# A change to a kernel

A Trainium2 kernel in Tile. Each change is traced through the code before it is run; then its result is given, and at the end why.

## The inputs

From the reference program:

~~~python
D_MODEL = 1024
BATCH = 1
SEQ = 512
DEPTH = 2
MEM_LEN = 256
GRID_W = 64
CHUNK = 128
Q_BLOCK = 128
EPS = 1e-6
GM_GROUPS = 4
GM_GROUP_DIM = 128
GM_WIDTH = GM_GROUPS * GM_GROUP_DIM
HEAD_DIM = 64
N_Q_HEADS = 8
N_KV_HEADS = 2
Q_PER_KV = N_Q_HEADS // N_KV_HEADS
ATT_WIDTH = N_Q_HEADS * HEAD_DIM
KV_WIDTH = N_KV_HEADS * HEAD_DIM
ROPE_THETA = 10000.0
MIX_WIDTH = GM_WIDTH + ATT_WIDTH
IN_WIDTH = 2 * GM_WIDTH + ATT_WIDTH + 2 * KV_WIDTH
SPLITS = (GM_WIDTH, 2 * GM_WIDTH, 2 * GM_WIDTH + ATT_WIDTH, 2 * GM_WIDTH + ATT_WIDTH + KV_WIDTH)
X_HEADS = 4
X_HEAD_DIM = D_MODEL // X_HEADS
N_EXPERTS = 16
EC_FACTOR = 2
EXPERT_FF = 1024
kernel_name = 'hybrid_gmlp_gqa_ec_encoder'
_drawn_inputs = setup_inputs
def setup_inputs(seed: int = 0) -> dict:
    key = jax.random.key(seed)
    ks = jax.random.split(key, 24)
    def nrm(k, shape, scale):
        return jax.random.normal(k, shape, jnp.float32) * scale
    def gain(k, shape):
        return 1.0 + 0.05 * jax.random.normal(k, shape, jnp.float32)
    L, D = DEPTH, D_MODEL
    return {
        'x': nrm(ks[0], (BATCH, SEQ, D), 1.0),
        'mem': nrm(ks[1], (BATCH, MEM_LEN, D), 1.0),
        'mix_norm_g': gain(ks[2], (L, D)),
        'w_in': nrm(ks[3], (L, D, IN_WIDTH), D ** -0.5),
        'gm_v_norm_g': gain(ks[4], (L, GM_WIDTH)),
        'gm_w_s': nrm(ks[5], (L, GM_GROUPS, CHUNK, CHUNK), CHUNK ** -0.5),
        'gm_b_s': gain(ks[6], (L, GM_GROUPS, CHUNK)),
        'q_norm_g': gain(ks[7], (L, HEAD_DIM)),
        'k_norm_g': gain(ks[8], (L, HEAD_DIM)),
        'branch_norm_g': gain(ks[9], (L, 2, GM_WIDTH)),
        'w_out': nrm(ks[10], (L, MIX_WIDTH, D), MIX_WIDTH ** -0.5),
        'xattn_norm_g': gain(ks[11], (L, D)),
        'mem_norm_g': gain(ks[12], (D,)),
        'xattn_w_q': nrm(ks[13], (L, D, D), D ** -0.5),
        'xattn_w_kv': nrm(ks[14], (L, D, 2 * D), D ** -0.5),
        'xattn_w_o': nrm(ks[15], (L, D, D), D ** -0.5),
        'ffn_norm_g': gain(ks[16], (L, D)),
        'w_router': nrm(ks[17], (L, D, N_EXPERTS), D ** -0.5),
        'w_gate': nrm(ks[18], (L, N_EXPERTS, D, EXPERT_FF), D ** -0.5),
        'w_up': nrm(ks[19], (L, N_EXPERTS, D, EXPERT_FF), D ** -0.5),
        'w_down': nrm(ks[20], (L, N_EXPERTS, EXPERT_FF, D), EXPERT_FF ** -0.5),
        'final_norm_g': gain(ks[21], (D,)),
    }
def setup_inputs(seed=0):
    import zlib
    import numpy as np
    out = dict(_drawn_inputs(seed))
    spreads = {}
    factors = {'xattn_norm_g': 5.971, 'mem_norm_g': 5.861, 'ffn_norm_g': 2.703}
    for name, (base, spread) in spreads.items():
        noise = np.random.default_rng([zlib.crc32(name.encode()), seed]).standard_normal(out[name].shape)
        drawn = base * np.exp(spread * noise) if base else spread * noise
        out[name] = jnp.asarray(drawn.astype(out[name].dtype))
    for name, factor in factors.items():
        out[name] = (out[name] * factor).astype(out[name].dtype)
    return out
~~~

## The kernel

This version passes the check below. Parts that the changes do not touch are left out, as marked.

~~~python
from collections import deque
import functools
import itertools
import math
from contextlib import ExitStack
import numpy as np
import concourse.bass as bass
import concourse.mybir as mybir
F32 = mybir.dt.float32
F32R = mybir.dt.float32r
I32 = mybir.dt.int32
BF16 = mybir.dt.bfloat16
# ... lines 13 to 15 left out
PSUM = bass.MemoryType.PSUM
P = 128
D = 1024
S = 512
L = 2
M = 256
TT = S // P
KD = D // P
NE = 16
# ... lines 25 to 28 left out
class Packed:
    def __init__(self):
        self.specs, self.used = [], 0
    def piece(self, ap, name, lead, k0, kw, c0, cw, experts=None, inner=False):
        ne = 1 if experts is None else len(experts)
        n = P * ne * kw * cw
        at = self.used
        self.used += n
        self.specs.append((at, name, lead, k0, kw, c0, cw, experts, inner))
        v = ap[at:at + n].rearrange("(p n) -> p n", p=P)
        if experts is None:
# ... lines 40 to 43 left out
    def filled(self, g):
        out = np.empty(self.used, np.float32)
        for at, name, lead, k0, kw, c0, cw, experts, inner in self.specs:
            w = g[name][lead[0]]
            if experts is None:
                for i in lead[1:]:
                    w = w[i]
                b = w[k0 * P:(k0 + kw) * P, c0:c0 + cw].reshape(kw, P, cw).transpose(1, 0, 2)
            else:
                b = np.stack([w[e][k0 * P:(k0 + kw) * P, c0:c0 + cw].reshape(kw, P, cw) for e in experts])
                b = b.transpose(2, 1, 0, 3) if inner else b.transpose(2, 0, 1, 3)
            out[at:at + b.size] = b.reshape(-1)
        return out
class InOrder:
    def __init__(self, tc):
        self.tc, self.strict, self.last = tc, False, None
    def __call__(self, ins):
        if self.strict and self.last is not None:
            self.tc.add_manual_dep(ins.ins, self.last.ins.name, mybir.DependencyInfo(
                mybir.DependencyClass.NoSync, mybir.DependencyReason.DATA), reason="in order")
        self.last = ins
        return ins
def build(tc, a, out, packed):
    nc = tc.nc
    te = InOrder(tc)
    es = ExitStack()
    ent = es.enter_context
    def pool(stack, name, bufs=1, **kw):
        return stack.enter_context(tc.tile_pool(name=name, bufs=bufs, reuse_waits="tile", **kw))
    base = pool(es, "base")
    wk = pool(es, "wk", 2)
    pair = pool(es, "pair", 2)
    RD, RM = 3, 14
    kvp = pool(es, "kvp", 2, side="right")
    KV_FROM = 2
# ... lines 79 to 84 stand in the diff
    def bank2():
        turn[0] ^= 1
        return bank("ms"[turn[0]])
    def slot(shape, dt, nm, hold=False):
# ... lines 89 to 95 stand in the diff
        return t
    def piece(w, k0, kw, c0, cw, experts=None, inner=False):
        return packed.piece(a["packed"], w[0], w[1:], k0, kw, c0, cw, experts, inner)
    latest = [None]
    def split_ps(p, hi, lo, col=None):
        if col is None:
            first = nc.scalar.activation(hi, p, AF.Copy)
            nc.vector.tensor_tensor(lo, p, hi.bitcast(F32), op=ALU.subtract)
        else:
            first = nc.scalar.activation(hi, p, AF.Copy, scale=col)
            nc.vector.scalar_tensor_tensor(lo, p, col, hi.bitcast(F32), op0=ALU.mult, op1=ALU.subtract)
        latest[0] = first
        return first
    def mm3(o, lh, ll, rh, rl, start, stop):
        te(nc.tensor.matmul(o, lh, rh, start=start, stop=False))
        te(nc.tensor.matmul(o, lh, rl, start=False, stop=False))
        te(nc.tensor.matmul(o, ll, rh, start=False, stop=stop))
    def sumsq(dst, src, n):
        j = wk.tile([P, 512], BF16, name="junk", bufs=1)
        return nc.scalar.activation(j[:, 0:n], src, AF.Square, accum_out=dst)
    def rstd_from(dst, ssq, n, more=None):
        sh = list(ssq.shape)
        w = max(math.prod(sh[1:]), TT)
        if len(sh) == 2:
            v, t = (wk.tile([P, w], F32, name=nm, tag=f"{nm}{w}")[:, 0:sh[1]] for nm in ("nv", "nt"))
        else:
            v, t = (wk.tile(sh, F32, name=nm, tag=f"{nm}{w}") for nm in ("nv", "nt"))
        vec = nc.vector
        if more is None:
            vec.tensor_scalar(v, ssq, n * EPS, None, op0=ALU.add)
        else:
            vec.scalar_tensor_tensor(v, ssq, n * EPS, more, op0=ALU.add, op1=ALU.add)
        y = dst.bitcast(I32)
        vec.tensor_scalar(y, v.bitcast(I32), 1, None, op0=ALU.arith_shift_right)
        vec.tensor_scalar(y, y, -1, 0x5F3759DF, op0=ALU.mult, op1=ALU.add)
        vec.tensor_tensor(t, dst, dst, op=ALU.mult)
        vec.tensor_tensor(t, t, v, op=ALU.mult)
        vec.scalar_tensor_tensor(t, t, -10 / 3, t, op0=ALU.add, op1=ALU.mult)
        vec.scalar_tensor_tensor(dst, t, 5.0, dst, op0=ALU.add, op1=ALU.mult)
        c = 3 / 8 * n ** 0.5
        vec.scalar_tensor_tensor(t, dst, -9 / 128 * c, dst, op0=ALU.mult, op1=ALU.mult)
        vec.tensor_tensor(t, t, v, op=ALU.mult)
        return vec.scalar_tensor_tensor(dst, t, 1.5 * c, dst, op0=ALU.add, op1=ALU.mult)
    pe = [None]
    def warm(n, after):
        p = bank("acc")
        for _ in range(n):
            nosync(te(nc.tensor.matmul(p[:, 0:P], ident, ident, start=True, stop=True)), after, "fills a wait")
    def x_stats():
        return (wk.tile([P, 2, TT], F32, name="ssq_x", tag="ssq_x"), wk.tile([P, TT], F32, name="r_x", tag="r_x"))
    def half_sumsq(ssq, t, half, src=None):
        return sumsq(ssq[:, half, t:t + 1], (x if src is None else src)[:, t, half * 512:(half + 1) * 512], 512)
    def tsl(t):
        return slice(t * P, (t + 1) * P)
    def nosync(after, before, why):
        tc.add_manual_dep(after.ins, before.ins.name,
                          mybir.DependencyInfo(mybir.DependencyClass.NoSync, mybir.DependencyReason.DATA), reason=why)
    WARM = (10, ((4, 4, 3, 2), (2, 2, 2, 1)), 2)
    x = base.tile([P, TT, D], F32, name="x")
    xin = a["x"].rearrange("(t p) d -> p t d", p=P)
    nc.sync.dma_start(x[:, 0], xin[:, 0])
    ident = base.tile([P, P], F32, name="ident")
    nc.scalar.dma_start(ident, a["cst"][:, 0:P])
    cols = base.tile([P, 80], F32, name="cols")
    nc.scalar.dma_start(cols, a["cols"])
    rkc = base.tile([P, P + 1], F32, name="rkc")
    earlier, slots = rkc[:, 0:P], rkc[:, P:]
    wrt = base.tile([P, KD, L * NE], F32, name="wrt")
    sel = base.tile([P, L, NE], F32, name="sel")
    ones = base.tile([P, 1], F32, name="ones")
    nc.vector.memset(ones, 1.0)
    ones_b = base.tile([P, 64], BF16, name="ones_b")
    nc.vector.memset(ones_b, 1.0)
    idle = pair.tile([P, P], F32, name="idle", tag="x")
    nc.gpsimd.memset(idle, 0.0)
    rm0 = wk.tile([P, 1], F32, name="m", bufs=4)
    nc.scalar.copy(rm0, ones)
    p = bank("acc")
    for _ in range(8):
        te(nc.tensor.matmul(p[:, 0:P], idle, idle, start=True, stop=True))
    C_MIX, C_XAT, C_FFN, C_BR, C_MEM, C_BS = 0, 16, 32, 48, 64, 72
    def col(base_, l, k):
        return cols[:, base_ + l * 8 + k:base_ + l * 8 + k + 1]
    def x_transposed(hs, t, halves=(0, 1), tag=None):
        for half in halves:
            p = bank(tag) if tag else bank2()
            for kk in range(4):
                k = half * 4 + kk
                te(nc.tensor.transpose(p[:, tsl(kk)], x[:, t, tsl(k)], ident))
            p3 = p.rearrange("p (k s) -> p k s", k=4)
            last = split_ps(p3, hs[half][0][:, :, tsl(t)], hs[half][1][:, :, tsl(t)])
        return last
    aT_turn, aTp = [0], [None]
    def aT_pair(nm):
        aT_turn[0] ^= 1
        pl, tag = (pair, "x") if aT_turn[0] else (aTp[0], "aT")
        return tuple(pl.tile([P, 4, S], F32R, name=nm + i, tag=tag) for i in "hl")
    def stream(wp, src, c0, width, gain=None):
        kp = 2048 // width
        w, r0, nk = src
        for k0 in range(0, nk, kp):
            wt = load(piece(w, r0 + k0, kp, c0, width), kp, width)
            yield from split_w(wp, wt, k0, gain)
    def split_w(wp, wt, k0, gain=None):
        kp, width = wt.shape[1], wt.shape[2]
        n = 512 // width
        for s0 in range(0, kp, n):
            hi = wp.tile([P, n, width], F32R, name="wh", tag="wh")
            lo = wp.tile([P, n, width], F32R, name="wl", tag="wl")
# ... lines 205 to 208 left out
    def tok_group(wp, tag, aT, src, c0, width, evac, gain=None, post=None, mids=(), by=None, parts=None):
# ... lines 210 to 212 left out
        def mm(part, t):
            for k, wh, wl in part:
                h, lo = aT[k // 4]
                mm3(banks[t][:, 0:width], h[:, k % 4, tsl(t)], lo[:, k % 4, tsl(t)], wh, wl, k == 0, k == nk - 1)
        held = []
# ... lines 218 to 241 left out
    def kv_tiles():
        while "k" in order:
            order.remove("k")
        return kvp.tile([P, KD, M], F32, name="KT", tag="k"), kvp.tile([P, 2, D], F32, name="V", tag="k")
# ... lines 246 to 310 left out
    for l in range(L):
# ... lines 312 to 316 left out
        ring[0] = pool(s2, f"ringd{l}", RD, side="right")
        atp = pool(s2, f"atp{l}", 2)
        s1 = ExitStack()
        at = pool(s1, f"at{l}")
# ... lines 321 to 336 left out
        rows = at.tile([P, 768], F32, name="rows")
# ... lines 338 to 382 left out
        def kv_mm(half, t):
            if not parts[half]:
                kv_split(half)
            for k, wh, wl in parts[half]:
                h, lo = hT[half]
# ... lines 388 to 391 left out
        for i in range(len(seq) + lag):
            if i < len(todo):
                weights = latest[0]
                last = x_transposed(hT, todo[i][1], (todo[i][0],), "acc")
# ... lines 396 to 399 left out
        for half, t in todo:
# ... lines 401 to 409 left out
        HALF = (slice(0, 64), slice(64, P))
# ... lines 411 to 416 left out
        def k_stack(i):
            if i == 0:
                kp.append(pair_transposed(kd, 0))
            p, own, other = kp[0], HALF[i], HALF[1 - i]
# ... lines 421 to 439 left out
        def q_stack(h):
            p = pair_transposed(qd, h)
            both = []
            for i in range(2):
                own, other = HALF[i], HALF[1 - i]
# ... lines 445 to 458 left out
            pt = at.tile([P, S], F32, name="P", bufs=7)
# ... lines 460 to 491 left out
        def v_parts(n=KD):
            for (k, wh, wl), in itertools.islice(v_stream, n):
                for t in range(TT):
                    h, lo = hT[k // 4]
# ... lines 496 to 561 left out
        if l == 0:
# ... lines 563 to 568 left out
            KT, V = kv_tiles()
# ... lines 570 to 592 left out
        def q_group(n):
            ac = [bank("acc") for _ in range(4)]
            for part in stream(wp, (("xattn_w_q", l), 0, KD), n * 512, 512, (C_XAT, l)):
                for k, wh, wl in part:
                    h, lo = hT[k // 4]
# ... lines 598 to 601 left out
        def scores(hp):
            Ps, kk = [], []
            for i in range(2):
                h = 2 * hp + i
                hi = xb.tile([P, 2, M], F32R, name="kh", bufs=2)
                lo = xb.tile([P, 2, M], F32R, name="kl", bufs=2)
# ... lines 608 to 620 left out
                pt = xb.tile([P, 2, M], F32, name="P", bufs=8)
# ... lines 622 to 632 left out
        def p_turned(hp, i):
# ... lines 634 to 637 left out
            for mt in range(2):
# ... lines 639 to 641 left out
                ph, pl = pp[:, 2 * mt], pp[:, 2 * mt + 1]
# ... lines 643 to 645 left out
        def attended(hp, i, PT, banks):
            h = 2 * hp + i
            Vh = xb.tile([P, 2, M], F32R, name="Vh", tag="kh" if l == 0 else "Vh", bufs=2 if l == 0 else 1)
            Vl = xb.tile([P, 2, M], F32R, name="Vl", tag="kl" if l == 0 else "Vl", bufs=2 if l == 0 else 1)
            split_ps(V[:, :, h * M:(h + 1) * M], Vh, Vl)
            for c in range(2):
                o = banks()
                for mt in range(2):
                    mm3(o, Vh[:, mt, tsl(c)], Vl[:, mt, tsl(c)], PT[mt][0], PT[mt][1], mt == 0, mt == 1)
# ... lines 655 to 657 left out
        early = [p_turned(0, i) for i in range(2)] if l > 0 else []
        q_group(1)
        P1 = scores(1)
        wo0 = kvp.tile([P, 4, 512], F32, name="w", tag="k")
        w_o = (("xattn_w_o", l), 0, KD)
# ... lines 663 to 666 left out
        for hp in range(2):
            oT.append(aT_pair("o"))
            for i in range(2):
                if hp == 0 or l == 0:
                    attended(hp, i, early[i] if early else p_turned(hp, i), lambda: bank("acc"))
# ... lines 672 to 682 left out
        if l > 0:
            turned = {}
            mids = []
            for i in range(2):
                mids.append(lambda i=i: turned.update({i: p_turned(1, i)}))
                mids.append(lambda i=i: attended(1, i, turned[i], bank2))
            first_o(mids)
        s3.close()
        s2.close()
        rst = ExitStack()
        xk = pool(rst, f"xk{l}", 2, side="right")
        ring[0] = pool(rst, f"ringm{l}", RM, side="right")
        order.extend(["w"] * 7 + ["k"] + ["w"] * (RM - 8) + ["k", "w"])
# ... lines 696 to 698 left out
        plg, pl = bank("s"), bank("s")
        pl = pl[:, 0:2 * TT * NE].rearrange("p (h t e) -> p h t e", h=2, t=TT)
        lgA = wk.tile([P, TT, NE], F32, name="lgA", bufs=1)
        xt2 = pool(dense, f"x2t{l}", 2)
        x2t = {}
        def x2_transposed(t, half):
            x2t[t, half] = xt2.tile([P, 4, P], F32, name="x2t")
            nq = 2 if half and t == TT - 1 else 1
            w = 4 // nq
            for q in range(nq):
                p = bank("m" if nq == 1 else "acc")
                for kk in range(w):
                    te(nc.tensor.transpose(p[:, tsl(kk)], x[:, t, tsl(half * 4 + q * w + kk)], ident))
                c0 = half * 512 + q * w * P
                if nq == 2:
                    dst = wk.tile([P, 1], F32, name="m", bufs=4) if q == 0 else ssq[:, 1, t:t + 1]
                    j = wk.tile([P, 512], BF16, name="junk", bufs=1)[:, 0:w * P]
                    xq = x[:, t, c0:c0 + w * P]
                    nc.vector.scalar_tensor_tensor(j, xq, 1.0, xq, op0=ALU.mult, op1=ALU.mult, accum_out=dst)
                    if q == 0:
                        nc.vector.tensor_tensor(ssq[:, 0, t:t + 1], ssq[:, 0, t:t + 1], dst, op=ALU.add)
                else:
                    half_sumsq(ssq, t, half)
                (nc.vector.tensor_copy if q else nc.scalar.copy)(
                    x2t[t, half][:, q * w:(q + 1) * w], p[:, 0:w * P].rearrange("p (k s) -> p k s", k=w))
        lgp = {}
        def x2_logits(t, half):
            for kk in range(4):
                pe[0] = te(nc.tensor.matmul(plg[kk * 32:(kk + 1) * 32, tsl(t)], wrt[:, half * 4 + kk], x2t[t, half][:, kk],
                                         start=True, stop=True))
            if half == 1:
                lgp[t] = (xt2.tile([P, P], F32, name="lgp", bufs=1) if t < TT - 1 else
                          xt2.tile([P, 4, P], F32, name="lg3", tag="x2t")[:, 0])
                nc.scalar.copy(lgp[t], plg[:, tsl(t)])
            elif t == TT - 1:
                lgp[0] = xt2.tile([P, 4, P], F32, name="lg0", tag="x2t")
                nc.scalar.copy(lgp[0], plg.rearrange("p (t s) -> p t s", t=TT))
        def x2_summed(t, half):
            pe[0] = te(nc.tensor.matmul(pl[:, half, t], lgp[t] if half else lgp[0][:, t], sel[:, l], start=True, stop=True))
        def half0_summed():
            for t in range(TT):
                x2_summed(t, 0)
            nc.scalar.copy(lgA, pl[:, 0])
        def x2_done(t):
            x2_transposed(t, 1)
            if t > 1:
                x2_summed(t - 2, 1)
            if t > 0:
                x2_logits(t - 1, 1)
        xk0 = []
        def split_first(i):
            hi, lo = (xk.tile([P, 2, M], F32R, name=nm, tag=nm) for nm in ("xkh", "xkl"))
            nc.scalar.activation(hi, x[:, 2 * i:2 * i + 2, 0:M], AF.Copy)
            nc.gpsimd.tensor_tensor(lo, x[:, 2 * i:2 * i + 2, 0:M], hi.bitcast(F32), op=ALU.subtract)
            xk0.append((hi, lo))
        mids = [(0, 0), (0, 1), (1, 0), (0, 2), (1, 1), (0, 3), (1, 2), (1, 3)]
# ... lines 755 to 760 stand in the diff
        dense.close()
        wps.close()
        mo = ExitStack()
        ex1 = pool(mo, f"ex{l}")
        mp = pool(mo, f"mo{l}")
        lg = mp.tile([P, TT, NE], F32, name="lg", tag="hs0")
        sm = wk.tile([P, TT], F32, name="sm")
        aff = mp.tile([P, TT, NE + 2], F32, name="aff")
        def bc(v):
            return v[:, :, None].broadcast_to([P, TT, NE])
        last = rstd_from(rx, ssq[:, 0], D, ssq[:, 1])
        nosync(nc.vector.tensor_tensor(lg, pl[:, 1], lgA, op=ALU.add), last, "ready later")
        nc.vector.tensor_reduce(sm, lg, axis=AX.X, op=ALU.max)
        nc.vector.tensor_tensor(lg, lg, bc(sm), op=ALU.subtract)
        nc.vector.tensor_tensor(lg, lg, bc(rx), op=ALU.mult)
        nc.scalar.activation(lg, lg, AF.Exp)
        nc.vector.tensor_reduce(sm, lg, axis=AX.X, op=ALU.add)
# ... lines 778 to 783 stand in the diff
            n = 2 if pr == 0 else 1
            for e in range(2):
                for h in range(n):
                    p, w = bank2(), TT // n
                    for t in range(h * w, (h + 1) * w):
                        pe[0] = te(nc.tensor.transpose(p[:, tsl(t - h * w)],
                                                    aff[:, t, 2 * pr + e:2 * pr + e + 1].broadcast_to([P, P]), ident))
                    (nc.vector.tensor_copy if h and e == 0 else nc.scalar.copy)(
                        ab[e][:, h * w * P:(h + 1) * w * P], p[:, 0:w * P])
            return ab
        last_xg = [None]
        def rank_first():
            warm(WARM[0], pe[0])
            rs_ = [bank2() for _ in range(2)]
            for r in rs_:
                pe[0] = te(nc.tensor.matmul(r[:, 0:TT], ident, earlier[:, 0:1].broadcast_to([P, TT]), start=True, stop=False))
            ab = rank_rows(0)
            p = bank2()
            pe[0] = te(nc.tensor.transpose(p[:, 0:P], slots.broadcast_to([P, P]), ident))
            number = mp.tile([P, CAP], F32, name="number", tag="xT")
            nc.scalar.copy(number, p[:, 0:CAP])
            scratch = ex1.tile([P, 8 * S], BF16, name="cmp", tag="e")
            oG = mp.tile([P, TT, P], F32R, name="oG", tag="oS", bufs=2)
            def one_hot(e):
                es = slice(e * CAP, (e + 1) * CAP)
                return nc.vector.tensor_tensor(oG[:, :, es], number[:, None, :].broadcast_to([P, TT, CAP]),
                                               rs_[e][:, 0:TT][:, :, None].broadcast_to([P, TT, CAP]), op=ALU.is_equal)
            def counted(e, c, k, cols, stop=False):
                pe[0] = te(nc.tensor.matmul(rs_[e][:, k:k + 1], c[:, cols], ones_b[:, 0:1], start=False, stop=stop))
            for e in range(2):
                behind = []
                for j in range(TT):
                    i = (e * TT + j) % 6 * (S + P)
                    c = scratch[:, i:i + S + P]
                    own = aff[:, j, e:e + 1]
                    w = (j + 1) * P
                    nc.vector.tensor_scalar(c[:, 0:w], ab[e][:, 0:w], own, None, op0=ALU.is_lt)
                    if w < S:
                        nc.gpsimd.tensor_scalar(c[:, w:S], ab[e][:, w:S], own, None, op0=ALU.is_le)
                    nc.vector.scalar_tensor_tensor(c[:, S:], ab[e][:, tsl(j)], own, earlier,
                                                   op0=ALU.is_equal, op1=ALU.mult)
                    warm(WARM[1][e][j], pe[0])
                    for f in behind:
                        f()
                    behind = [functools.partial(counted, e, c, t, tsl(t)) for t in range(j + 1, TT)]
                    for t in range(j + 1):
                        counted(e, c, t, tsl(t))
                    counted(e, c, j, slice(S, S + P), j == TT - 1)
                    if (e, j) == (1, 1):
                        one_hot(0)
            last = one_hot(1)
            return oG, last
        def slots_turned(pr, oG):
            oSs[pr] = mp.tile([P, S], F32R, name="oS", bufs=2)
            p = bank2()
            for t in range(TT):
                te(nc.tensor.transpose(p[:, tsl(t)], oG[:, t].bitcast(F32), ident))
            nc.scalar.copy(oSs[pr], p)
        def rank_compare(pr, e, ab):
            res = []
            for j in range(TT):
                if j % 2 == 0:
                    two = xk.tile([P, 2, S], BF16, name="cmp", tag=("xkh", "xkl")[j // 2])
                c = two[:, j % 2]
                own = aff[:, j, 2 * pr + e:2 * pr + e + 1]
                tie = wk.tile([P, 512], BF16, name="junk", bufs=1)[:, 0:P]
                nc.vector.scalar_tensor_tensor(tie, ab[e][:, tsl(j)], own, earlier, op0=ALU.is_equal, op1=ALU.mult)
                nc.vector.scalar_tensor_tensor(c[:, tsl(j)], ab[e][:, tsl(j)], own, tie, op0=ALU.is_lt, op1=ALU.add)
                if j > 0:
                    nc.vector.tensor_scalar(c[:, 0:j * P], ab[e][:, 0:j * P], own, None, op0=ALU.is_lt)
                if j + 1 < TT:
                    nc.vector.tensor_scalar(c[:, (j + 1) * P:], ab[e][:, (j + 1) * P:], own, None, op0=ALU.is_le)
                res.append(c)
            return res
        def rank_count(pr, cs):
            p = bank2()
            for j in range(TT):
                for e in range(2):
                    te(nc.tensor.matmul(p[e * 64:(e + 1) * 64], ones_b, cs[e][j], start=j == 0, stop=j == TT - 1))
            oSs[pr] = mp.tile([P, S], F32R, name="oS", bufs=2)
            nc.vector.tensor_scalar(oSs[pr], p, slots, None, op0=ALU.is_equal)
        wg_, wu_, wd_ = ("w_gate", l), ("w_up", l), ("w_down", l)
# ... lines 866 to 875 stand in the diff
            return t
        def second_load(src, k0, c0):
            order.rotate(-1)
            t = again.pop(0)
            for i in range(2):
                k1 = k0 + 2 * i
                nc.sync.dma_start(t[:, i], piece(src, k1, 2, c0, 512))
            return t.rearrange("p i k c -> p (i k) c")
        again = []
        def both_load(src, ee, k0, c0, cw, kw):
            t = slot([P, 2, kw, cw], F32, "w")
            nc.sync.dma_start(t, piece(src, k0, kw, c0, cw, ee))
# ... lines 888 to 931 stand in the diff
                    split_tokens(c)
                p, w = bank2(), M + 4 if c == 3 else M
                for t in range(TT):
                    xkh, xkl = split[c][t // 2]
                    te(nc.tensor.matmul(p[:, 0:w], oG[:, t], xkh[:, t % 2], start=t == 0, stop=False))
# ... lines 937 to 969 stand in the diff
        if l + 1 < L:
            kv = {}
            def kv_start():
                kv["out"] = kv_tiles()
                kv["mT"] = [slot([P, KD, M], F32R, "mT", True) for _ in range(2)]
                kv["hi"], kv["lo"] = (slot([P, KD, M], F32R, "wkv", True) for _ in range(2))
                kv["mem"] = load(mem_src, 2, D)
            def kv_load(u):
                kv["w"] = load(piece(("xattn_w_kv", l + 1), 0, KD, u * M, M), KD, M)
            def kv_split(k0):
                for k in range(k0, k0 + 4, 2):
                    split_ps(kv["w"][:, k:k + 2], kv["hi"][:, k:k + 2], kv["lo"][:, k:k + 2])
            def kv_products(u):
                mh, ml = kv["mT"]
                ac = [bank("acc") for _ in range(2)]
                for k in range(KD):
                    wh, wl = kv["hi"][:, k], kv["lo"][:, k]
                    for c in range(2):
                        if u < 4:
                            mm3(ac[c][:, 0:M], wh[:, tsl(c)], wl[:, tsl(c)], mh[:, k], ml[:, k], k == 0, k == KD - 1)
                        else:
                            mm3(ac[c][:, 0:M], mh[:, k, tsl(c)], ml[:, k, tsl(c)], wh, wl, k == 0, k == KD - 1)
                if u == 7:
                    order.extend("w" * 4)
                for c in range(2):
                    dst = kv["out"][0][:, 2 * u + c] if u < 4 else kv["out"][1][:, c, (u - 4) * M:(u - 3) * M]
                    nc.scalar.copy(dst, ac[c][:, 0:M])
            step0 = 8 * KV_FROM
            planned(step0, kv_start)
            planned(step0 + 1, lambda: mem_scaled(kv["mem"], nc.gpsimd))
            for k2 in range(KD // 2):
                planned(step0 + 2 + k2, lambda k2: mem_turned(kv["mem"], kv["mT"], k2), k2)
            for u in range(8):
                planned(step0 + 4 + 4 * u, kv_load, u)
                planned(step0 + 5 + 4 * u, kv_split, 0)
# ... lines 1005 to 1022 stand in the diff
                todo[0].insert(min(1, len(todo[0])), lambda: rr.extend(rank_rows(q)))
                d = 1 if pr == 0 else 0
# ... lines 1025 to 1036 stand in the diff
            hTs = [None, None]
            def hidden(n, ga, ua):
                hs = mp.tile([P, 512], F32, name="hs", tag=f"hs{n}")
                nc.scalar.activation(hs, ga, AF.Silu, scale=rs1)
                nc.vector.scalar_tensor_tensor(hs, ua, rs1, hs, op0=ALU.mult, op1=ALU.mult)
                return hs
            def hidden_transposed(n, hs):
                p = bank2()
                for j in range(4):
                    te(nc.tensor.transpose(p[:, tsl(j)], hs[:, tsl(j)], ident))
# ... lines 1047 to 1053 stand in the diff
                    for t in range(TT):
                        o = bank2()[:, 0:cw]
                        te(nc.tensor.matmul(o, oSs[pr][:, tsl(t)], yh, start=True, stop=False))
                        te(nc.tensor.matmul(o, oSs[pr][:, tsl(t)], yl, start=False, stop=True))
                        xs_ = x[:, t, c0:c0 + cw]
                        nc.vector.tensor_tensor(xs_, o, xs_, op=ALU.add)
                        if final is not None:
                            final.added(c0, cw, t)
                    if c0 + cw == D:
                        oSs.pop(pr)
                return add
            def weights(part, acc, lhs):
                for k, ws in part:
                    for e in range(2):
                        te(nc.tensor.matmul(acc[e * 64:(e + 1) * 64], lhs(k)[:, e * 64:(e + 1) * 64], ws[e],
                                  start=k == 0, stop=k == KD - 1))
            hss = []
            for n in range(2):
                acc = [bank("acc") for _ in range(2)]
                for k0 in (0, 4):
                    if pr == 0:
                        loads = [(gi, k1, first_load(src, k1, n * 512))
                                 for k1 in (k0, k0 + 2) for gi, src in enumerate((wg_, wu_))]
                        parts = [(gi, [(k1 + i, [w[:, i, e] for e in range(2)]) for i in range(2)]) for gi, k1, w in loads]
                    else:
                        pairs = [[wload(src, e, k0, n * 512) for src in (wg_, wu_)] for e in ee]
                        parts = [(gi, [(k0 + i, [pairs[e][gi][:, i] for e in range(2)]) for i in range(4)])
                                 for gi in range(2)]
                    for i, (gi, part) in enumerate(parts):
                        if pr == 0 and n == 0 and i % 2 == 0:
                            if k0 + i == 0:
                                step(0, 1)
                            elif k0 + i < 6:
                                step(k0 // 4 + 2)
                        weights(part, acc[gi], lambda k: xT[:, k])
                    if n == 1 and k0 == 0:
                        hidden_transposed(0, hss[0])
# ... lines 1091 to 1100 stand in the diff
            if last:
                twos = tuple((k0, 2) for k0 in range(0, KD, 2))
                parts = [(0, 512, twos), (512, 256, twos), (768, 256, ((0, 4), *twos[2:]))]
            else:
                parts = [(c0, 512, ((0, 4), (4, 4))) for c0 in (0, 512)]
            final = Final() if last and l + 1 == L else None
            add = None
            for n, (c0, cw, chunks) in enumerate(parts):
                y = bank("acc")[:, 0:cw]
                for k0, kw in chunks:
                    if last:
                        wd = both_load(wd_, ee, k0, c0, cw, kw)
                    else:
                        wd = [second_load((*wd_, ee[e]), k0, c0) if pr == 0 and n == 1 and k0 == 0 else
                              wload(wd_, ee[e], k0, c0, cw, kw) for e in range(2)]
                    weights([(k, [wd[e][:, k - k0] for e in range(2)]) for k in range(k0, k0 + kw)], y,
                            lambda k: hTs[k // 4][:, k % 4])
                    if n == 0 and k0 + kw == 4:
                        hidden_transposed(1, hss[1])
                    if n > 0 and k0 + kw == 4:
                        add()
                    if last and l + 1 < L and n == 1 and k0 == 4:
                        for t in range(TT):
                            x_transposed(hT_next, t, (0,))
                            half_sumsq(x_next[0], t, 0)
                    if not last:
                        between(4 + 2 * n + k0 // 4)
                if final is not None and n + 1 == len(parts):
                    final.load_gain()
                add = scatter(c0, cw, y)
            if last:
# ... lines 1132 to 1145 stand in the diff
        rst.close()
        if l + 1 < L:
            KT, V = kv["out"]
    es.close()
_BIG = ("w_in", "w_out", "xattn_w_q", "xattn_w_kv", "xattn_w_o", "w_gate", "w_up", "w_down")
def host_arrays(inp):
    f = np.float32
    g = {k: np.asarray(v) for k, v in inp.items()}
    arr = {}
    arr["x"] = np.ascontiguousarray(g["x"].reshape(S, D))
    arr["mem"] = np.ascontiguousarray(g["mem"].reshape(M, D))
    def cols(v):
        return v.reshape(-1, P).T
    arr["cols"] = np.ascontiguousarray(np.concatenate(
        [cols(g["mix_norm_g"]), cols(g["xattn_norm_g"]), cols(g["ffn_norm_g"]), cols(g["branch_norm_g"]),
         cols(g["mem_norm_g"]), cols(g["gm_b_s"])], axis=1))
    qk = []
    for l in range(L):
        for v in (g["q_norm_g"][l], g["k_norm_g"][l]):
            qk += [v, v.reshape(32, 2)[:, ::-1].reshape(64)]
    row = np.stack([np.concatenate([g["gm_v_norm_g"][l]] + qk[4 * l:4 * l + 4]) for l in range(L)])
    arr["rows"] = np.ascontiguousarray(np.broadcast_to(row, (P,) + row.shape))
    arr["fg"] = np.ascontiguousarray(np.broadcast_to(g["final_norm_g"], (P, D)))
    arr["wsT"] = np.ascontiguousarray(g["gm_w_s"].transpose(3, 0, 1, 2).reshape(P, L * 4, P))
    arr["wrt"] = np.ascontiguousarray(g["w_router"].reshape(L, KD, P, NE).transpose(2, 1, 0, 3).reshape(P, KD, L * NE))
    arr["sel"] = np.ascontiguousarray(np.tile(np.eye(32, dtype=f), (4, 1)).reshape(P, L, NE))
    t = np.arange(S)
    fr = np.exp((-math.log(10000.0) * np.arange(16, dtype=f) / f(16)).astype(f)).astype(f)
    ang = np.concatenate([(t // 64).astype(f)[:, None] * fr, (t % 64).astype(f)[:, None] * fr], axis=1)
    c, s = np.cos(ang).astype(f), np.sin(ang).astype(f)
    c2 = np.repeat(c, 2, axis=1)
    s2 = np.stack([-s, s], axis=-1).reshape(S, 64)
    rope = np.stack([c2, s2]).reshape(2, TT, P, 64).transpose(2, 0, 1, 3)
    arr["rope"] = np.ascontiguousarray(rope.astype(f))
    arr["cst"] = np.concatenate([np.eye(P, dtype=f), np.triu(np.ones((P, P), f), 1),
                                 (np.arange(P, dtype=f) % CAP)[:, None]], axis=1)
    return arr
def kernel(**inputs):
# ... lines 1184 to 1188 left out
    a = {k: nc.dram_tensor("i_" + k, v.shape, mybir.dt.from_np(v.dtype), kind="ExternalInput").ap()
# ... lines 1190 to 1192 left out
    a["packed"] = nc.dram_tensor("i_packed", (total,), F32, kind="ExternalInput").ap()
    packed = Packed()
    out = nc.dram_tensor("o_x", (S, D), F32, kind="ExternalOutput").ap()
# ... lines 1196 to 1200 left out
    return r.results[0]["o_x"].reshape(1, S, D)
~~~

## The check

Each version is built for the chip and then run in the instruction-level simulator with its race detector on. The run must end, and the outputs must be finite and agree with the reference within bounds. A version can fail by a data race, a semaphore race, a deadlock, NaN or inf, wrong values, a read of memory that it has not written, or a refusal by the build. The simulator fills memory that was never written with NaN and refuses most reads of bytes that still belong to an earlier tile. Tile gives a tile its slot at its first write; tiles of one tag take their slots in the order in which the code first writes them, while other ready work may be reordered; a deadlock over slots is found when the kernel is built. The race detector takes semaphore waits and drains, with what follows from them, as order. Queue order serves between TensorE's matmuls and transposes, except in the row-tile case below; on another engine it does not order a compute instruction's write after an earlier compute instruction's read, whatever the distance. It also counts as data races, when nothing orders them, two engines on one PSUM bank and 32-partition quadrant, reads included; two matmuls from different row tiles of one tiling mode into one bank and quadrant; and two Pool instructions in which different Q7 cores both read or both write the same 16 partitions, the cores being counted from each operand's start partition. A wait on an engine's compute instruction covers its earlier compute instructions. Most reads of SBUF or PSUM bytes last written under another tensor's name are refused, padding included.

## Change 1, to the kernel above

~~~diff
--- before.py
+++ after.py
@@ -79,6 +79,8 @@
     ring, more = [None], [None, None]
     order = deque()
     ps = ent(tc.tile_pool(name="ps", bufs=4, space=PSUM))
+    rows_p = ent(tc.tile_pool(name="rows", bufs=1, space=bass.MemoryType.DRAM))
+    W = D + NE + 2
     def bank(tag):
         return ps.tile([P, 512], F32, name=tag, tag=tag, bufs=4 if tag == "acc" else 2)
     turn = [0]
@@ -89,7 +91,8 @@
         kind = order.popleft() if order else "w"
         if order and not hold and kind != "y":
             order.append(kind)
-        return {"w": ring[0], "k": kvp, "e": more[0], "y": more[1]}[kind].tile(shape, dt, name=nm, tag=kind)
+        pl, tag = {"w": (ring[0], "w"), "k": (kvp, "k"), "e": (more[0], "e"), "y": (more[1], "y"), "x": (pair, "x")}[kind]
+        return pl.tile(shape, dt, name=nm, tag=tag)
     def load(src, b, c):
         t = slot([P, b, c], F32, "w")
         nc.sync.dma_start(t, src)
@@ -755,6 +758,9 @@
         tok_group(wp, "acc", oT, w_o, 512, 512, o_evac(1), post=x2_done,
                   mids=[functools.partial((x2_transposed, x2_logits)[f], t, 0) for f, t in mids] + [half0_summed] +
                        [functools.partial(split_first, i) for i in range(2)])
+        rows_d = rows_p.tile([S, W], F32, name=f"rows{l}")
+        for t in range(TT):
+            nc.scalar.dma_start(rows_d[tsl(t), 0:D], x[:, t])
         x2_logits(TT - 1, 1)
         x2_summed(TT - 2, 1)
         x2_summed(TT - 1, 1)
@@ -778,6 +784,7 @@
         nc.vector.reciprocal(sm, sm)
         nc.vector.tensor_tensor(aff[:, :, 0:NE], lg, bc(sm), op=ALU.mult)
         nc.gpsimd.tensor_copy(aff[:, :, NE:], rx[:, :, None].broadcast_to([P, TT, 2]))
+        nc.gpsimd.dma_start(rows_d.rearrange("(t p) w -> p t w", p=P)[:, :, D:], aff)
         oSs = {}
         def rank_rows(pr):
             ab = [mp.tile([P, S], F32, name="ab", tag=f"hs{e}") for e in range(2)]
@@ -866,10 +873,7 @@
         def wload(src, e, k0, c0, cw=512, kw=4):
             return load(piece((*src, e), k0, kw, c0, cw), kw, cw)
         def first_load(src, k0, c0):
-            if not xs and c0 > 0 and k0 == 6:
-                t = pair.tile([P, 2, 2, 512], F32, name="w", tag="x")
-            else:
-                t = slot([P, 2, 2, 512], F32, "w")
+            t = slot([P, 2, 2, 512], F32, "w")
             nc.sync.dma_start(t, piece(src, k0, 2, c0, 512, (0, 1), True))
             if k0 == c0 == 0:
                 again.append(t)
@@ -888,44 +892,48 @@
             return [t[:, i] for i in range(2)]
         rsl = mp.tile([P, 8], F32, name="rsl")
         gx = mp.tile([P, 8], F32, name="gx")
-        def gather(pr, src, first=None):
+        ey, lp = ExitStack(), [None]
+        eyp = pool(ey, f"ey{l}")
+        def late():
+            if lp[0] is None:
+                ey.close()
+                lp[0] = pool(mo, f"late{l}")
+            return lp[0]
+        def scalars(pr, own, aff_at):
+            nc.gpsimd.tensor_copy(rsl[:, pr:pr + 1], own[:, aff_at[2]:aff_at[2] + 1])
+            for e in range(2):
+                sl = slice(e * 64, (e + 1) * 64)
+                nc.gpsimd.tensor_copy(gx[sl, pr:pr + 1], own[sl, aff_at[e]:aff_at[e] + 1])
+        def gather_first(oG, last):
             split = {}
             def split_tokens(c):
                 f = slice(c * M, (c + 1) * M)
                 split[c] = []
-                early = pr == 0 and c == 1
                 for i in range(2):
-                    if early:
+                    if c == 1:
                         xkh = mp.tile([P, 2, M], F32R, name="xkh", tag=f"hT{i}")
                         xkl = mp.tile([P, 2, M], F32R, name="xkl", tag=f"hs{i}")
                     else:
                         w = M + 4 if c == 3 else M
                         xkh, xkl = (xk.tile([P, 2, w], F32R, name=nm, tag=nm) for nm in ("xkh", "xkl"))
-                    hi = nc.scalar.activation(xkh[:, :, 0:M], src[i][:, :, f], AF.Copy)
-                    eng = nc.vector if early else nc.gpsimd
-                    lo = eng.tensor_tensor(xkl[:, :, 0:M], src[i][:, :, f], xkh[:, :, 0:M].bitcast(F32), op=ALU.subtract)
+                    src = x[:, 2 * i:2 * i + 2, f]
+                    hi = nc.scalar.activation(xkh[:, :, 0:M], src, AF.Copy)
+                    eng = nc.vector if c == 1 else nc.gpsimd
+                    lo = eng.tensor_tensor(xkl[:, :, 0:M], src, xkh[:, :, 0:M].bitcast(F32), op=ALU.subtract)
                     if c == 3:
-                        for k, own in ((M, 2 * pr), (M + 2, NE)):
+                        for k, own in ((M, 0), (M + 2, NE)):
                             own = aff[:, 2 * i:2 * i + 2, own:own + 2]
                             nc.scalar.activation(xkh[:, :, k:k + 2], own, AF.Copy)
                             nc.gpsimd.tensor_tensor(xkl[:, :, k:k + 2], own, xkh[:, :, k:k + 2].bitcast(F32),
                                                     op=ALU.subtract)
-                    if early:
-                        nosync(lo, first[1], "not waited for yet")
-                    elif pr == 0 and c == 2:
+                    if c == 1:
+                        nosync(lo, last, "not waited for yet")
+                    elif c == 2:
                         nosync(hi, last_xg[0], "not waited for yet")
                     split[c].append((xkh, xkl))
-            if pr == 0:
-                split[0] = xk0
-                split_tokens(1)
-                oG = first[0]
-                warm(WARM[2], pe[0])
-            else:
-                oG = mp.tile([P, TT, P], F32R, name="oG", tag="hs0")
-                p = bank2()
-                for t in range(TT):
-                    te(nc.tensor.transpose(p[:, tsl(t)], oSs[pr][:, tsl(t)].bitcast(F32), ident))
-                nc.scalar.copy(oG, p.rearrange("p (t s) -> p t s", t=TT))
+            split[0] = xk0
+            split_tokens(1)
+            warm(WARM[2], pe[0])
             xT = mp.tile([P, KD, P], F32, name="xT", tag="xT")
             def gathered(c, between=None):
                 if c not in split:
@@ -937,33 +945,44 @@
                     te(nc.tensor.matmul(p[:, 0:w], oG[:, t], xkl[:, t % 2], start=False, stop=t == TT - 1))
                     if between is not None and t == 2:
                         between()
-                xg = (wk.tile([P, M], F32, name="xg", tag="junk", bufs=1) if pr == 0 and c != 1 else
+                xg = (wk.tile([P, M], F32, name="xg", tag="junk", bufs=1) if c != 1 else
                       mp.tile([P, M], F32, name="xg", tag="hs1"))
                 last_xg[0] = nc.scalar.copy(xg, p[:, 0:M])
                 if c == 3:
-                    nc.vector.tensor_copy(rsl[:, pr:pr + 1], p[:, M + 2:M + 3])
+                    nc.vector.tensor_copy(rsl[:, 0:1], p[:, M + 2:M + 3])
                     for e in range(2):
                         sl = slice(e * 64, (e + 1) * 64)
-                        nc.vector.tensor_copy(gx[sl, pr:pr + 1], p[sl, M + e:M + e + 1])
+                        nc.vector.tensor_copy(gx[sl, 0:1], p[sl, M + e:M + e + 1])
                 return xg
-            def turned(c, xg):
-                p = bank2()
-                for i in range(2):
-                    te(nc.tensor.transpose(p[:, tsl(i)], xg[:, tsl(i)], ident))
-                g2 = cols[:, C_FFN + l * 8 + 2 * c:C_FFN + l * 8 + 2 * c + 2]
-                nc.vector.tensor_tensor(xT[:, 2 * c:2 * c + 2], p[:, 0:M].rearrange("p (i s) -> p i s", i=2),
-                                        g2[:, :, None].broadcast_to([P, 2, P]), op=ALU.mult)
             def step(c, more=None):
                 xg = gathered(c)
                 if more is None:
-                    return turned(c, xg)
-                turned(more, gathered(more, lambda: turned(c, xg)))
-            return oG, xT, step, gathered, turned
+                    return turned(xT, 2 * c, xg)
+                turned(xT, 2 * more, gathered(more, lambda: turned(xT, 2 * c, xg)))
+            return xT, step
+        def turned(xT, k, xg):
+            p, n = bank2(), xg.shape[1] // P
+            for i in range(n):
+                te(nc.tensor.transpose(p[:, tsl(i)], xg[:, tsl(i)], ident))
+            g2 = cols[:, C_FFN + l * 8 + k:C_FFN + l * 8 + k + n]
+            nc.vector.tensor_tensor(xT[:, k:k + n], p[:, 0:n * P].rearrange("p (i s) -> p i s", i=n),
+                                    g2[:, :, None].broadcast_to([P, n, P]), op=ALU.mult)
+        def gather(pr):
+            xg = late().tile([P, W], F32, name="xr")
+            nc.gpsimd.iota(xg[:, 0:S], [[1, S]], base=0, channel_multiplier=0, allow_small_or_imprecise_dtypes=True)
+            at = wk.tile([P, 1], F32, name="m", bufs=4)
+            nc.vector.scalar_tensor_tensor(xg[:, S:2 * S], oSs[pr].bitcast(F32), 1.0, xg[:, 0:S], op0=ALU.mult,
+                                           op1=ALU.mult, accum_out=at)
+            idx = mp.tile([P, 1], I32, name="idx")
+            nc.vector.tensor_copy(idx, at)
+            nc.gpsimd.indirect_dma_start(xg, None, rows_d, bass.IndirectOffsetOnAxis(ap=idx, axis=0))
+            scalars(pr, xg, (D + 2 * pr, D + 2 * pr + 1, D + NE))
+            return xg
         oG, last = rank_first()
-        oG, xT, step = gather(0, (x[:, 0:2], x[:, 2:4]), (oG, last))[0:3]
-        more[:] = ex1, mp
-        order.extend("ey")
-        xs = []
+        xT, step = gather_first(oG, last)
+        more[:] = ex1, eyp
+        order.extend("xxe")
+        order.insert(14, "y")
         plan = {}
         def planned(step, f, *args):
             plan.setdefault(divmod(step, 8), []).append(functools.partial(f, *args))
@@ -1005,18 +1024,18 @@
                 planned(step0 + 6 + 4 * u, kv_split, 4)
                 planned(step0 + 7 + 4 * u, kv_products, u)
         carry = []
-        def experts(pr, oG, xT, step, hT_next, x_next):
+        def experts(pr, xT, hT_next, x_next):
             ee = (2 * pr, 2 * pr + 1)
             rs1 = rsl[:, pr:pr + 1]
             q = pr + 1
             todo = [[] for _ in range(8)]
-            rr, cc, gg, xg = [], {}, [], {}
+            rr, cc, xg, xT_next = [], {}, [], []
             def later(i, f, *args):
                 todo[i].append(functools.partial(f, *args))
-            def next_gathered(c):
-                xg[c] = gg[3](c)
-            def next_turned(c):
-                gg[4](c, xg[c])
+            def next_turned(half):
+                if not half:
+                    xT_next.append(mp.tile([P, KD, P], F32, name="xT", tag="xT"))
+                turned(xT_next[0], 4 * half, xg[0][:, 512 * half:512 * half + 512])
             todo[0] += carry
             carry.clear()
             if q < NE // 2:
@@ -1025,12 +1044,9 @@
                 for e in range(2):
                     later(e + d, lambda e: cc.update({e: rank_compare(q, e, rr)}), e)
                 later(2 + d, lambda: rank_count(q, cc))
-                later(3, lambda: gg.extend(gather(q, xs)))
-                later(4, next_gathered, 0)
-                for c in range(3):
-                    later(5 + c, next_turned, c)
-                    later(5 + c, next_gathered, c + 1)
-                carry.append(functools.partial(next_turned, 3))
+                later(3 + d, lambda: xg.append(gather(q)))
+                for half in range(2):
+                    later(5 + d + half, next_turned, half)
             def between(i):
                 for f in todo[i] + plan.get((pr, i), []):
                     f()
@@ -1047,7 +1063,7 @@
                 hTs[n] = mp.tile([P, 4, P], F32, name=f"hT{n}")
                 nc.vector.tensor_copy(hTs[n], p.rearrange("p (j s) -> p j s", j=4))
             def scatter(c0, cw, y):
-                yhl = mp.tile([P, 2, 512], F32R, name="yhl", tag="y")
+                yhl = late().tile([P, 2, 512], F32R, name="yhl")
                 yh, yl = yhl[:, 0, 0:cw], yhl[:, 1, 0:cw]
                 split_ps(y, yh, yl, gx[:, pr:pr + 1])
                 def add():
@@ -1091,10 +1107,6 @@
                     between(2 * n + k0 // 4)
                     if pr == 0 and n == 0 and k0 == 4:
                         slots_turned(0, oG)
-                    if pr == 0 and n == 1 and k0 == 4:
-                        for i in range(2):
-                            xs.append(pair.tile([P, 2, D], F32, name="xs", tag="x"))
-                            nc.scalar.copy(xs[i], x[:, 2 * i:2 * i + 2])
                 hss.append(hidden(n, *acc))
             te.strict = True
             last = q == NE // 2
@@ -1132,14 +1144,15 @@
                 add()
             else:
                 carry.append(add)
-            return gg[0:3]
-        state = [oG, xT, step]
+            return xT_next[0] if xT_next else None
         for pr in range(NE // 2):
             if pr + 1 == NE // 2 and l + 1 < L:
+                while "x" in order:
+                    order.remove("x")
                 hT_next, x_next = [aT_pair("a")], x_stats()
             else:
                 hT_next = x_next = None
-            state = experts(pr, *state, hT_next, x_next)
+            xT = experts(pr, xT, hT_next, x_next)
         te.strict = False
         order.clear()
         mo.close()
~~~

### Trace

1. The hunks in order.
 - Pools: DRAM pool `rows_p` and `W = 1024 + 16 + 2 = 1042`.
 - `slot` gains kind "x" (pool `pair`, tag "x").
 - After the output projection, `rows_d` [512, 1042] gets x by four scalar-queue DMAs.
 - After `aff`, a gpsimd DMA writes columns 1024 to 1041.
 - `first_load` always uses `slot`.
 - New pool `eyp`, replaced through `late()`; new `scalars` on gpsimd.
 - `gather_first` keeps the matmul gather for pair 0; `turned` takes xT and k.
 - New `gather` uses iota, a one-hot dot and an indirect DMA.
 - `order` gets "xxe" and a "y" at index 14.
 - `experts` has a new plan; `yhl` moves to `late()`; the `xs` copies go; "x" leaves `order` before the last pair.

2. Does `rows_d` hold the right bytes? x[:, t] fills rows tP..tP+127, columns 0:1024. The source `aff` is [P, 4, 18], and the destination view `[:, :, D:]` is [P, 4, 18]. All 1042 columns are therefore written under `rows_d`. The scatter adds to x come later in the code, so a write-after-read dependency on a tracked tile protects the DMA reads. `aff[:, :, NE:]` is rx, so column D+NE is rstd. Closed.

3. Are the new operands in `gather` sound? `xg` is [P, 1042]. Iota writes 0..511 as fp32 in columns 0:512. The vector op multiplies `oSs[pr]` (one 1.0 per slot row) by it into columns 512:1024, with the sum in `at`. The sum is one integer below 512, exact in fp32, and copied to int32 `idx`. The indirect DMA comes from gpsimd, as the Trainium skill's DMA page requires, and overwrites every column. It needs `idx`, which follows both the vector read of iota and the scratch write. Closed.

4. Do the indices in `turned` match? For pair 0, c = 0..3 gives k = 0, 2, 4, 6 with n = 2. For later pairs, half = 0, 1 gives k = 0, 4 with n = 4, filling one 512-column bank. The gain columns are C_FFN + 8l + k. The name `turned` is also a dict for l > 0, but `first_o(mids)` runs the lambdas before the `def` rebinds it. Closed.

5. Is "y" drawn before `late()` closes `eyp`? Write the 16 earlier kinds as A0..A15, as the printed extend leaves them; lines 696 to 698 are left out. The deque is A0..A13, y, A14, A15, x, x, e. Pair 0 draws 16 first loads (4 per k0, two k0, two n). The 15th is y (n = 1, k1 = 6, gate), and it is not appended again. The first `late()` is in `gather(1)` at step 3 + d = 4, in the down phase after those matmuls are issued. Afterwards the front is A15, x, x, e, which are the four down loads of n = 0. The two `second_load` rotations then meet A0 and A1, the tiles in `again`. The count agrees.

6. Can the "x" slots block? At `kv_start` (pair 2, step 0), 8 + 24 + 4 = 36 draws have passed since that point, and 36 mod 19 = 17. After `kv_tiles` removes "k", the held draws may be w, w, w, x on this count. `kv_products(7)` is step 16 + 35 = 51, pair 6, so those tiles end before pair 7's `aT_pair`. Each is 8 x 256 x 4 = 8192 bytes, and so is the tag. The four returned "w" entries exceed the ring's free count only as turns, which delays a load. No cycle is seen.

7. Reuse of `xT`, `xr` and `oS`: `xT` of the next pair is first written at step 5 (step 6 for pair 0), after the gate and up matmuls. `xr` is last read at step 6 (7 for pair 0), and the next iota is at step 3 of the following pair. `oS` has two slots: oG, oSs[0], oSs[1] over oG, whose last read is `slots_turned` at step 1. Closed.

8. Space: the 8192-byte "y" leaves `mp`; `late` holds 4168 + 4096 bytes before padding, and `idx` is small. The growth is about a hundred bytes, and the total cannot be formed.

9. The gpsimd copies in `scalars`, for pair 1. First: `nc.gpsimd.tensor_copy(rsl[:, pr:pr + 1], own[:, ...])`, partitions 0..127, where core 4 reads and writes 64..79. Second: e = 0, partitions 0..63, cores 0 to 3, the same cores as before. Third: e = 1, `sl = slice(64, 128)`, both operands starting at partition 64. The check counts cores from the operand's start partition, so core 0 serves 64..79, core 1 serves 80..95, up to core 3 at 112..127. Core 0 in the third and core 4 in the first both read `xr` partitions 64..79, and both write partitions 64..79 (`gx` and `rsl`).

10. Does anything order the first before the third? The first waits for the indirect DMA, and the others need the same DMA. The first writes `rsl` column pr and the third writes `gx[64:128, pr]`; the read columns differ (1040 against 1027 for pair 1). No bytes written by one are touched by another, so no dependency arises and Tile emits no semaphore wait between them. No other engine's result stands between. The Trainium skill's GPSIMD page says consecutive Pool instructions are not a barrier between the Q7 cores; a core starts its next share when its own is done. The removed version made these copies with `nc.vector`, where no such split exists. The suspicion holds, for each pair from 1 to 7 in both layers.

11. Remaining places: iota and the `rsl` copies start at partition 0, so they agree among themselves in core mapping. The `yhl` move and the new carry keep the adds in order. `oSs.pop(pr)` follows the reads by `gather`.

12. Weighing: values, indices, slot turns and DMA order close on the printed lines. The unordered Pool copies at start partition 64 against the copy at start 0 arise on every schedule that places them next to each other, as the code does. The build risk over space stays unsettled but small. The forecast is a data race reported between the Pool instructions of `scalars`.

Verdict before the run: it fails with a data race (chance of passing: 17 in 100).

### Result

The version passed the check.

## Why change 1 passed

A near version deadlocked:

~~~text
DeadlockException: Deadlock detected!
Tile w_4255 (needed by I-4256, InstDMACopy from kernel.py::98) is waiting for a slot of tag 'y' of pool 'mo0' (bufs=1); all of that tag's slots are held by late_4241.
Tile w_4494 (needed by I-4495, InstDMACopy from kernel.py::98) is waiting for a slot of tag 'e' of pool 'ex0' (bufs=1); all of that tag's slots are held by w_4253.
Tile w_4496 (needed by I-4497, InstDMACopy from kernel.py::98) is waiting for a slot of tag 'w' (without tag= or offset=, a tile's tag is its name) of pool 'ringm0' (bufs=14); all of that tag's slots are held by w_3951, w_3953, w_4303, w_4305, w_4327, w_4329, w_4331, w_4399, w_4401, w_4403, w_4448, w_4450, w_4452, w_4454.
[cut]
~~~

From that version to this one:

~~~diff
--- before.py
+++ after.py
@@ -893,9 +893,11 @@
         rsl = mp.tile([P, 8], F32, name="rsl")
         gx = mp.tile([P, 8], F32, name="gx")
-        late = []
-        def shared():
-            if not late:
-                late.append(mp.tile([P, D + W], F32, name="late", tag="y"))
-            return late[0]
+        ey, lp = ExitStack(), [None]
+        eyp = pool(ey, f"ey{l}")
+        def late():
+            if lp[0] is None:
+                ey.close()
+                lp[0] = pool(mo, f"late{l}")
+            return lp[0]
         def scalars(pr, own, aff_at):
             nc.gpsimd.tensor_copy(rsl[:, pr:pr + 1], own[:, aff_at[2]:aff_at[2] + 1])
@@ -967,5 +969,5 @@
                                     g2[:, :, None].broadcast_to([P, n, P]), op=ALU.mult)
         def gather(pr):
-            xg = shared()[:, D:]
+            xg = late().tile([P, W], F32, name="xr")
             nc.gpsimd.iota(xg[:, 0:S], [[1, S]], base=0, channel_multiplier=0, allow_small_or_imprecise_dtypes=True)
             at = wk.tile([P, 1], F32, name="m", bufs=4)
@@ -979,6 +981,7 @@
         oG, last = rank_first()
         xT, step = gather_first(oG, last)
-        more[:] = ex1, mp
-        order.extend("xxey")
+        more[:] = ex1, eyp
+        order.extend("xxe")
+        order.insert(14, "y")
         plan = {}
         def planned(step, f, *args):
@@ -1061,5 +1064,6 @@
                 nc.vector.tensor_copy(hTs[n], p.rearrange("p (j s) -> p j s", j=4))
             def scatter(c0, cw, y):
-                yh, yl = (shared().bitcast(F32R)[:, i * 512:i * 512 + cw] for i in range(2))
+                yhl = late().tile([P, 2, 512], F32R, name="yhl")
+                yh, yl = yhl[:, 0, 0:cw], yhl[:, 1, 0:cw]
                 split_ps(y, yh, yl, gx[:, pr:pr + 1])
                 def add():
~~~

The likeliest break is the turn of the single "y" slot, because the buffers that replace it live until the layer ends. Here `order.insert(14, "y")` makes y the 15th draw: the gate load with n = 1, k1 = 6 of pair 0. `slot` never appends "y" again. The first `late()` comes in `gather(1)`, through `between(4)`, after the matmuls on that weight are issued. `ey.close()` can therefore retire the weight before `late{l}` needs space.

The near version had `order.extend("xxey")`, so y was the 20th of 20 entries. The 16 first loads use the older turns, and the n = 0 down loads draw x, x, e, y. `between(4)` runs after the first two of these, so `shared()` fills tag "y" first. The message agrees: `late_4241` holds "y", `w_4253` holds "e", and `w_4255` waits for "y". `late` serves every later pair, so that slot would never be freed. The deciding rule is stated with the check, and the build message agrees with it: first writes of one tag take slots in code order.

No race was reported among the three copies of `scalars`. The check counts such a pair as a race unless a wait or drain orders it, so the pass points to an order in the built program; the run does not show which wait gives it.

The trace in hindsight. Step 10 went wrong: "no dependency arises and Tile emits no semaphore wait between them". It took the absence of shared bytes as proof that no wait exists, and step 12 then forecast the race from the "unordered Pool copies", leaving 17 in 100 for a pass. The copies in question are `nc.gpsimd.tensor_copy(rsl[:, pr:pr + 1], ...)` and the e = 1 copy into `gx`. No generated wait was examined. Synchronisation here is the builder's work, so distinct bytes alone could not support so firm a forecast. The core count in step 9 holds: core 4 and core 0 do share partitions 64 to 79, a real hazard on trn2 if unordered. The passing version still has these lines. Which wait separates them is not shown.

Step 5 was right and decisive. Its recount holds: 16 entries, y as draw 15, then A15, x, x, e, then A0 and A1 for `second_load`. Step 6 also recounts: 8 + 24 + 4 = 36, and 36 mod 19 = 17. The weighing should have ranked this closed slot-order risk as the main one.

To carry over. When a long-lived tile takes over a slot that a rotating load order also names, count the draws to show that the last load on that slot comes before the tile's first write. A suspected Pool core overlap under generated semaphores is a possibility until the waits are known, not a certainty.
